# First feed-forward sublayer on TensorE: waits split by operand in the opening gate/up quarters, and warm-up transposes before the first product

A Trainium2 kernel in raw Bass, reviewed for correctness before it was run.

## The reference

~~~python
import jax
import jax.numpy as jnp
from jax import lax
import numpy as np
D_MODEL = 1024
BATCH = 1
SEQ = 256
DEPTH = 2
D_FF = 2816
A_HEADS = 8
A_KV_HEADS = 2
A_HEAD_DIM = 64
WINDOW = 128
A_BLOCK = 128
B_HEADS = 4
B_KEY_DIM = 128
B_VAL_DIM = 128
B_CHUNK = 64
C_HEADS = 16
C_Q_RANK = 256
C_KV_RANK = 256
C_NOPE = 64
C_ROPE = 32
C_V = 64
C_QBLOCK = 128
ROPE_THETA = 10000.0
LN_EPS = 1e-5
RMS_EPS = 1e-6
DEEPNORM_ALPHA = (2 * DEPTH) ** 0.25
DEEPNORM_BETA = (8 * DEPTH) ** -0.25
N_EVEN = (DEPTH + 1) // 2
N_ODD = DEPTH // 2
N_SUB = 3
A_Q_W = A_HEADS * A_HEAD_DIM
A_KV_W = A_KV_HEADS * A_HEAD_DIM
B_K_W = B_HEADS * B_KEY_DIM
B_V_W = B_HEADS * B_VAL_DIM
HYB_SPLITS = (A_Q_W, A_KV_W, A_KV_W, B_K_W, B_K_W, B_K_W, B_V_W, B_V_W)
HYB_IN = sum(HYB_SPLITS)
HYB_OUT = A_Q_W + B_V_W
MLA_DOWN = C_Q_RANK + C_KV_RANK + C_ROPE
F32 = jnp.float32
kernel_name = 'hybrid_swa_hgrn2_mla_macaron_deepnorm_adaln'
def layer_norm(x, g, b):
    xf = x.astype(F32)
    mu = jnp.mean(xf, -1, keepdims=True)
    var = jnp.mean(jnp.square(xf - mu), -1, keepdims=True)
    return ((xf - mu) * lax.rsqrt(var + LN_EPS) * g + b).astype(x.dtype)
def rms_norm(x, w):
    xf = x.astype(F32)
    return (xf * lax.rsqrt(jnp.mean(xf * xf, -1, keepdims=True) + RMS_EPS) * w).astype(x.dtype)
def swiglu(h, w_gate, w_up, w_down):
    return (jax.nn.silu(h @ w_gate) * (h @ w_up)) @ w_down
def rope(x, pos):
    half = x.shape[-1] // 2
    freqs = ROPE_THETA ** (-jnp.arange(half, dtype=F32) / half)
    ang = pos.astype(F32)[..., None] * freqs
    ang = ang.reshape(ang.shape[:2] + (1,) * (x.ndim - 3) + (half,))
    cos, sin = jnp.cos(ang), jnp.sin(ang)
    x1, x2 = x[..., :half].astype(F32), x[..., half:].astype(F32)
    return jnp.concatenate([x1 * cos - x2 * sin, x1 * sin + x2 * cos], -1).astype(x.dtype)
def alibi_slopes(n):
    return 2.0 ** (-8.0 * jnp.arange(1, n + 1, dtype=F32) / n)
def window_attention(q, k, v, pos, sink):
    bsz, seq = q.shape[:2]
    nb = seq // A_BLOCK
    grp = A_HEADS // A_KV_HEADS
    def band(t):
        tp = jnp.pad(t, [(0, 0), (A_BLOCK, A_BLOCK)] + [(0, 0)] * (t.ndim - 2))
        tb = tp.reshape((bsz, nb + 2, A_BLOCK) + t.shape[2:])
        return jnp.concatenate([tb[:, :-2], tb[:, 1:-1], tb[:, 2:]], axis=2)
    kb, vb, pk = band(k), band(v), band(pos)
    qb = q.reshape(bsz, nb, A_BLOCK, A_KV_HEADS, grp, A_HEAD_DIM)
    pq = pos.reshape(bsz, nb, A_BLOCK)
    s = jnp.einsum('bnqhgd,bnkhd->bnhgqk', qb, kb).astype(F32) * (A_HEAD_DIM ** -0.5)
    qi = jnp.arange(A_BLOCK)[:, None] + A_BLOCK
    ki = jnp.arange(3 * A_BLOCK)[None, :]
    abs_k = jnp.arange(nb)[:, None, None] * A_BLOCK + ki[None] - A_BLOCK
    valid = (jnp.abs(qi - ki) <= WINDOW)[None] & (abs_k >= 0) & (abs_k < seq)
    dist = jnp.abs(pq[..., :, None] - pk[..., None, :]).astype(F32)
    slopes = alibi_slopes(A_HEADS).reshape(A_KV_HEADS, grp)[None, None, :, :, None, None]
    s = s - slopes * dist[:, :, None, None]
    s = jnp.where(valid[None, :, None, None], s, -jnp.inf)
    sink_l = sink.astype(F32).reshape(A_KV_HEADS, grp)[None, None, :, :, None, None]
    m = jnp.maximum(jnp.max(s, -1, keepdims=True), sink_l)
    p = jnp.exp(s - m)
    p = p / (jnp.sum(p, -1, keepdims=True) + jnp.exp(sink_l - m))
    o = jnp.einsum('bnhgqk,bnkhd->bnqhgd', p.astype(v.dtype), vb)
    return o.reshape(bsz, seq, A_Q_W)
def hgrn2_scan(q, k, v, logf):
    bsz, nh, seq, dk = q.shape
    dv = v.shape[-1]
    n = seq // B_CHUNK
    q, k, logf = [t.reshape(bsz, nh, n, B_CHUNK, dk) for t in (q, k, logf)]
    v = v.reshape(bsz, nh, n, B_CHUNK, dv)
    b = jnp.cumsum(logf, axis=3)
    b_mid = b[:, :, :, B_CHUNK // 2 - 1:B_CHUNK // 2]
    b_end = b[:, :, :, -1:]
    a = jnp.einsum('bhnck,bhnsk->bhncs', q * jnp.exp(b - b_mid), k * jnp.exp(b_mid - b))
    tri = jnp.tril(jnp.ones((B_CHUNK, B_CHUNK), bool))
    o_intra = jnp.einsum('bhncs,bhnsv->bhncv', jnp.where(tri, a, 0.0), v)
    d_state = jnp.einsum('bhnck,bhncv->bhnkv', k * jnp.exp(b_end - b), v)
    decay = jnp.exp(b_end[:, :, :, 0])
    def step(s_prev, inp):
        dec, ds = inp
        return dec[..., None] * s_prev + ds, s_prev
    _, s0 = lax.scan(step, jnp.zeros((bsz, nh, dk, dv), q.dtype),
                     (jnp.moveaxis(decay, 2, 0), jnp.moveaxis(d_state, 2, 0)))
    s0 = jnp.moveaxis(s0, 0, 2)
    o_inter = jnp.einsum('bhnck,bhnkv->bhncv', q * jnp.exp(b), s0)
    return (o_intra + o_inter).reshape(bsz, nh, seq, dv)
def hgrn2_bidir(hq, hff, hfb, hi, hg, lb, norm_w):
    bsz, seq = hq.shape[:2]
    def heads(t, d):
        return t.reshape(bsz, seq, B_HEADS, d).transpose(0, 2, 1, 3).astype(F32)
    q = jax.nn.silu(heads(hq, B_KEY_DIM))
    v = heads(hi, B_VAL_DIM)
    lbh = lb.astype(F32).reshape(B_HEADS, 1, B_KEY_DIM)
    def gates(hf):
        f = lbh + (1.0 - lbh) * jax.nn.sigmoid(heads(hf, B_KEY_DIM))
        return 1.0 - f, jnp.log(f)
    k_f, g_f = gates(hff)
    k_b, g_b = gates(hfb)
    flip = lambda t: jnp.flip(t, axis=2)
    o = hgrn2_scan(q, k_f, v, g_f) + flip(hgrn2_scan(flip(q), flip(k_b), flip(v), flip(g_b)))
    o = rms_norm(o, norm_w[:, None, :])
    o = o.transpose(0, 2, 1, 3).reshape(bsz, seq, B_V_W).astype(hg.dtype)
    return o * jax.nn.silu(hg)
def hybrid_mixer(h, pos, w_in, w_out, sink, lb, norm_w):
    bsz, seq, _ = h.shape
    offs = [int(o) for o in np.cumsum(HYB_SPLITS)[:-1]]
    aq, ak, av, bq, bff, bfb, bi, bg = jnp.split(h @ w_in, offs, axis=-1)
    o_a = window_attention(aq.reshape(bsz, seq, A_HEADS, A_HEAD_DIM),
                           ak.reshape(bsz, seq, A_KV_HEADS, A_HEAD_DIM),
                           av.reshape(bsz, seq, A_KV_HEADS, A_HEAD_DIM), pos, sink)
    o_b = hgrn2_bidir(bq, bff, bfb, bi, bg, lb, norm_w)
    return jnp.concatenate([o_a, o_b], axis=-1) @ w_out
def mla(h, pos, w_down, q_norm, kv_norm, w_uq, w_ukv, w_out):
    bsz, seq, _ = h.shape
    cq, ckv, kr = jnp.split(h @ w_down, [C_Q_RANK, C_Q_RANK + C_KV_RANK], axis=-1)
    q = (rms_norm(cq, q_norm) @ w_uq).reshape(bsz, seq, C_HEADS, C_NOPE + C_ROPE)
    q_nope, q_rope = q[..., :C_NOPE], rope(q[..., C_NOPE:], pos)
    kv = (rms_norm(ckv, kv_norm) @ w_ukv).reshape(bsz, seq, C_HEADS, C_NOPE + C_V)
    k_nope, v = kv[..., :C_NOPE], kv[..., C_NOPE:]
    k_rope = rope(kr, pos)
    scale = (C_NOPE + C_ROPE) ** -0.5
    nq = seq // C_QBLOCK
    qn_b = q_nope.reshape(bsz, nq, C_QBLOCK, C_HEADS, C_NOPE).swapaxes(0, 1)
    qr_b = q_rope.reshape(bsz, nq, C_QBLOCK, C_HEADS, C_ROPE).swapaxes(0, 1)
    def block(args):
        qn_i, qr_i = args
        s = (jnp.einsum('bqhd,bkhd->bhqk', qn_i, k_nope)
             + jnp.einsum('bqhr,bkr->bhqk', qr_i, k_rope)).astype(F32) * scale
        p = jax.nn.softmax(s, axis=-1).astype(v.dtype)
        return jnp.einsum('bhqk,bkhd->bqhd', p, v)
    o = lax.map(block, (qn_b, qr_b))
    return o.swapaxes(0, 1).reshape(bsz, seq, C_HEADS * C_V) @ w_out
def modulated_sublayer(x, mod, g, b, fn, res_w):
    shift, scale, gate = mod[:, 0, None, :], mod[:, 1, None, :], mod[:, 2, None, :]
    y = fn(x * (1.0 + scale) + shift)
    return layer_norm(DEEPNORM_ALPHA * x + res_w * (1.0 + gate) * y, g, b)
def setup_inputs(seed: int = 0) -> dict:
    key = jax.random.key(seed)
    ks = jax.random.split(key, 24)
    nrm = lambda k, shape, s: jax.random.normal(k, shape, F32) * s
    d = D_MODEL
    return {
        'x': nrm(ks[0], (BATCH, SEQ, d), 1.0),
        'c': nrm(ks[1], (BATCH, d), 1.0),
        'positions': jnp.broadcast_to(jnp.arange(SEQ, dtype=jnp.int32), (BATCH, SEQ)),
        'ada_w': nrm(ks[2], (DEPTH, d, N_SUB * 3 * d), 0.1 * d ** -0.5),
        'ada_b': nrm(ks[3], (DEPTH, N_SUB * 3 * d), 0.01),
        'ln_g': 1.0 + nrm(ks[4], (DEPTH, N_SUB, d), 0.01),
        'ln_b': nrm(ks[5], (DEPTH, N_SUB, d), 0.01),
        'ffn_w_gate': nrm(ks[6], (DEPTH, 2, d, D_FF), d ** -0.5),
        'ffn_w_up': nrm(ks[7], (DEPTH, 2, d, D_FF), d ** -0.5),
        'ffn_w_down': nrm(ks[8], (DEPTH, 2, D_FF, d), DEEPNORM_BETA * D_FF ** -0.5),
        'hyb_w_in': nrm(ks[9], (N_EVEN, d, HYB_IN), d ** -0.5),
        'hyb_w_out': nrm(ks[10], (N_EVEN, HYB_OUT, d), DEEPNORM_BETA * HYB_OUT ** -0.5),
        'attn_sink': nrm(ks[11], (N_EVEN, A_HEADS), 0.5),
        'hgrn_lb_logits': nrm(ks[12], (DEPTH + 1, B_K_W), 0.1),
        'hgrn_norm_w': 1.0 + nrm(ks[13], (N_EVEN, B_HEADS, B_VAL_DIM), 0.01),
        'mla_w_down': nrm(ks[14], (N_ODD, d, MLA_DOWN), d ** -0.5),
        'mla_q_norm': 1.0 + nrm(ks[15], (N_ODD, C_Q_RANK), 0.01),
        'mla_kv_norm': 1.0 + nrm(ks[16], (N_ODD, C_KV_RANK), 0.01),
        'mla_w_uq': nrm(ks[17], (N_ODD, C_Q_RANK, C_HEADS * (C_NOPE + C_ROPE)), C_Q_RANK ** -0.5),
        'mla_w_ukv': nrm(ks[18], (N_ODD, C_KV_RANK, C_HEADS * (C_NOPE + C_V)), C_KV_RANK ** -0.5),
        'mla_w_out': nrm(ks[19], (N_ODD, C_HEADS * C_V, d), DEEPNORM_BETA * (C_HEADS * C_V) ** -0.5),
    }
def reference(x, c, positions, ada_w, ada_b, ln_g, ln_b, ffn_w_gate, ffn_w_up, ffn_w_down,
              hyb_w_in, hyb_w_out, attn_sink, hgrn_lb_logits, hgrn_norm_w,
              mla_w_down, mla_q_norm, mla_kv_norm, mla_w_uq, mla_w_ukv, mla_w_out):
    bsz = x.shape[0]
    cond = jax.nn.silu(c)
    lb_all = jnp.cumsum(jax.nn.softmax(hgrn_lb_logits.astype(F32), axis=0), axis=0)
    for layer in range(DEPTH):
        mod = (cond @ ada_w[layer] + ada_b[layer]).reshape(bsz, N_SUB, 3, D_MODEL)
        ffn_pre = lambda h, l=layer: swiglu(h, ffn_w_gate[l, 0], ffn_w_up[l, 0], ffn_w_down[l, 0])
        ffn_post = lambda h, l=layer: swiglu(h, ffn_w_gate[l, 1], ffn_w_up[l, 1], ffn_w_down[l, 1])
        if layer % 2 == 0:
            e = layer // 2
            mixer = lambda h, e=e, l=layer: hybrid_mixer(h, positions, hyb_w_in[e], hyb_w_out[e],
                                                         attn_sink[e], lb_all[l], hgrn_norm_w[e])
        else:
            o = layer // 2
            mixer = lambda h, o=o: mla(h, positions, mla_w_down[o], mla_q_norm[o], mla_kv_norm[o],
                                       mla_w_uq[o], mla_w_ukv[o], mla_w_out[o])
        x = modulated_sublayer(x, mod[:, 0], ln_g[layer, 0], ln_b[layer, 0], ffn_pre, 0.5)
        x = modulated_sublayer(x, mod[:, 1], ln_g[layer, 1], ln_b[layer, 1], mixer, 1.0)
        x = modulated_sublayer(x, mod[:, 2], ln_g[layer, 2], ln_b[layer, 2], ffn_post, 0.5)
    return x
_drawn_inputs = setup_inputs
def setup_inputs(seed=0):
    import zlib
    import numpy as np
    out = dict(_drawn_inputs(seed))
    spreads = {}
    factors = {'ada_b': 6.899,
     'attn_sink': 8.0,
     'hgrn_lb_logits': 8.0,
     'hgrn_norm_w': 8.0,
     'mla_q_norm': 8.0,
     'mla_kv_norm': 8.0}
    for name, (base, spread) in spreads.items():
        noise = np.random.default_rng([zlib.crc32(name.encode()), seed]).standard_normal(out[name].shape)
        drawn = base * np.exp(spread * noise) if base else spread * noise
        out[name] = jnp.asarray(drawn.astype(out[name].dtype))
    for name, factor in factors.items():
        out[name] = (out[name] * factor).astype(out[name].dtype)
    return out
~~~

## The kernel before

This version passed the check below.

Parts that the change does not touch are left out, as marked.

~~~python
import math
from contextlib import ExitStack
import numpy as np
import concourse.bass as bass
from concourse import mybir
F32 = mybir.dt.float32
F32R = mybir.dt.float32r
I32 = mybir.dt.int32
ALU = mybir.AluOpType
ACT = mybir.ActivationFunctionType
AX = mybir.AxisListType
P = 128
D = 1024
SEQ = 256
DFF = 2816
KD = D // P
NT = SEQ // P
CW = 256
NCH = DFF // CW
DEPTH = 2
N_SUB = 3
ALPHA = (2 * DEPTH) ** 0.25
LN_EPS = 1e-5
RMS_EPS = 1e-6
TWO_PI = (6.28125, 0.001935005187988281, 3.019916033e-07)
RING = 6
RAW = 3
SLOT = 2048
ADA_RING = 6
PIECES = KD * 3
HEAD = 2 * KD
def build(nc, A, out):
# ... lines 33 to 38 left out
    ALL_SLOTS = base[-1]
    ffn_units = [2 * NCH * sum(k == "ffn" for k, _, _ in subs[:s]) for s in range(len(subs) + 1)]
    with ExitStack() as ctx:
        def sb(name, shape, dt=F32):
            return ctx.enter_context(nc.sbuf_tensor(name, shape, dt))
        def sem(name):
            return ctx.enter_context(nc.semaphore(name))
# ... lines 46 to 137 left out
        gate_dram = nc.dram_tensor("gate_scratch", (6, D), F32, kind="Internal").ap()
        banks = [ctx.enter_context(nc.psum_tensor(f"bank{i}", [P, 512], F32)) for i in range(8)]
        Y = [[banks[0], banks[1]], [banks[2], banks[3]]]
        G = [banks[4], banks[5]]
        T = [banks[6], banks[7]]
        raw_full = [sem(f"raw_full{i}") for i in range(RAW)]
        hi_ready = sem("hi_ready")
        lo_ready = [sem(f"lo_ready{i}") for i in range(RING)]
        slot_free = [sem(f"slot_free{i}") for i in range(RING)]
# ... lines 147 to 156 left out
        raw_ahead = [sem(f"raw_ahead{j}") for j in (7, 8)]
        hi_half = sem("hi_half")
        lo_half = sem("lo_half")
        head_tr = sem("head_tr")
        head_f = sem("head_f")
        head_hi = sem("head_hi")
        head_h = sem("head_h")
        head_full = [sem(f"head_full{a}") for a in range(HEAD)]
        gate_col_ready = sem("gate_col_ready")
# ... lines 166 to 192 left out
        hf_dve = sem("hf_dve")
        h_hi_ready = sem("h_hi_ready")
        h_ready = sem("h_ready")
        pool_step = sem("pool_step")
        ln_rows_in = sem("ln_rows_in")
# ... lines 198 to 212 left out
        s_max = sem("s_max")
        s_exp = sem("s_exp")
        p_tr = sem("p_tr")
        pT_ready = sem("pT_ready")
        pv_done = sem("pv_done")
        o_att = sem("o_att")
        sink_ready = sem("sink_ready")
        logf_ready = sem("logf_ready")
        mid_ready = sem("mid_ready")
        hexp_ready = sem("hexp_ready")
        end_ready = sem("end_ready")
        k_ready = sem("k_ready")
        hg_ready = sem("hg_ready")
        unit_ready = sem("unit_ready")
        hA_zero = sem("hA_zero")
        hA_done = sem("hA_done")
        hA_ready = sem("hA_ready")
        ho_done = sem("ho_done")
        sq_ready = sem("sq_ready")
        ms_ready = sem("ms_ready")
        rms_ready = sem("rms_ready")
        ho_ready = sem("ho_ready")
        o_tr = sem("o_tr")
        o_hi = sem("o_hi")
        o_ready = sem("o_ready")
        mla_in = sem("mla_in")
        rden_ready = sem("rden_ready")
        freq_ready = sem("freq_ready")
        angle_ready = sem("angle_ready")
        rot_ready = sem("rot_ready")
        kr_done = sem("kr_done")
        q_rot = sem("q_rot")
        qk4_tr = sem("qk4_tr")
        qk4_ready = sem("qk4_ready")
        c_ready = sem("c_ready")
        c_tr = sem("c_tr")
        c_out = sem("c_out")
        c_hi = sem("c_hi")
        cT_ready = sem("cT_ready")
        STAGE_PIECES = {0: (HEAD, 56), 2: (64, 100), 3: (100, 136), 5: (136, 144)}
        GATES_IN = {0: (0, 1), 2: (2, 3), 3: (4,), 5: (5,)}
        UNITS = [(c, t) for c in range(NCH - 2) for t in range(NT)] + \
            [(c, t) for t in range(NT) for c in range(NCH - 2, NCH)]
        FIRST_UNITS = [(c, t) for t in range(NT) for c in range(3)] + UNITS[6:]
        BACK = 6
        LAST = len(UNITS) - 1
        MIDDLE = 9
        def pieces_done(n):
            return n - sum(a < n for a in COLUMN)
        COLUMN = (1,)
        MIX_PIECES = range(56, 64)
        def ring_no(a):
            return a - len(MIX_PIECES) if a >= MIX_PIECES.stop else a
        head_raw = [arena[:, n:n + D] for n in (7168, 8192, 9216)] + [gate_row[:, :]]
        head_raw += [m_o[:, h, :] for h in range(2)] + ada_raw
        head_raw += head_raw[0:4]
        def first_block(t, k):
            n = (2 * t + k % 2) * P
            return T[1][:, n:n + P]
        APART = 6
        def raw_of(j):
            return m_o.rearrange("p t n -> p (t n)") if j == APART else w_raw[:, j % RAW, :]
        def units_of(s):
            return FIRST_UNITS if s == 0 else UNITS
        def unit_bank(s, i):
            if s == 0 and i < BACK:
                return (Y[0][0], Y[0][1], Y[1][0], Y[1][1], G[0], G[1])[i]
            return G[i % 2]
        def up_slot(s, c, k):
            if s == 0 and c < 3:
                return c + 3 * (k // 4)
            return base[s] + 3 * c + k // 4
        def down_slot(s, c):
            if s == 0 and c < 3:
                return 6 + c
            return base[s] + 3 * c + 2
        def early_third(s):
            return subs[s][0] in ("hyb", "mla")
        def mid_slots(i):
            c, t = UNITS[i]
            if i == 0 or i > 17:
                return []
            return [3 * (c + 1) + 2 if t else 3 * (c + 1)]
        def end_slots(i):
            c, t = UNITS[i]
            if i < 17:
                return [] if t else [3 * (c + 1) + 1] if i else [3, 4]
            return {17: [30, 31], 18: [32], 19: [33]}.get(i, [])
        def pieces_of(s):
            if s not in STAGE_PIECES:
                return {}
            a, end = STAGE_PIECES[s]
# ... lines 305 to 317 left out
        HG = [(512, 256), (2304, 512), (768, 512), (1280, 512), (1792, 512), (0, 512), (2816, 512)]
        HG_SLOT = [0, 1, 3, 5, 7, 9, 11]
        HG_T = (2, 3, 4, 5)
        PIECE_BANK = (0, 1) * 6 + (0, 0)
        PIECE = [(0, 0), (1, 0), (0, 1), (1, 1)] + [(g, m) for g in range(2, 7) for m in range(2)]
        HOUT = 13
        FREES = {("proj", 3): 0, ("kT", 0): 2, ("proj", 6): 4, ("proj", 8): 6, ("A", 0): 8, ("A", 2): 10, ("A", 6): 12}
# ... lines 325 to 358 left out
        OWIN = (0, 3)
        M_SLOT = {"uq": 3, "ukv": 4}
        M_CQ = 288
        MOUT = 11
        A0, P0, O0, R0 = 8, 14, 4, 2
        MLA_SCALE = 96 ** -0.5
# ... lines 365 to 418 left out
        M_KEYS = {0: 3, 2: 4, 4: 7, 6: 8, 8: 11, 10: 15, 14: 16}
# ... lines 420 to 433 left out
        M_FIRST = (0, M_CQ)
# ... lines 435 to 465 left out
        ENTRY_ACT = (0, 2, 3)
        ENTRY_DVE = (1,)
        SECOND_ACT = (0, 3, 4)
        SECOND_DVE = (1, 2, 6)
# ... lines 470 to 480 left out
        def _(sp):
# ... lines 482 to 517 left out
            def first_half(q, c):
                j, h = 3 * (q // 2) + c, q % 2
                if j >= RAW and h == 0:
                    sp.wait_ge(lo_half, j - RAW + 1)
                elif j >= RAW:
                    sp.wait_ge(lo_ready[j - RAW], 1)
# ... lines 524 to 537 left out
            for s, (kind, l, half) in enumerate(subs):
                if kind == "ffn":
# ... lines 540 to 547 left out
                    if s == 0:
# ... lines 549 to 553 left out
                        for j in (7, 8):
                            sp.wait_ge(lo_half, j - 2)
                            load_half(j, 0, SLOT // 2, raw_ahead[j - 7])
                        for j in (7, 8):
# ... lines 558 to 727 left out
        def _(act):
            def split_hi(j0, parts=(0, 1)):
# ... lines 730 to 732 left out
                if parts == (1,):
                    nc.scalar.activation(w_hi[:, j0 % RING, n // 2:n], raw_of(j0)[:, n // 2:n], ACT.Copy).then_inc(hi_ready, 1)
                    return
                if j0 == APART:
# ... lines 737 to 741 left out
                if j0 >= RING:
# ... lines 743 to 745 left out
                    else:
                        act.wait_ge(slot_free[old % RING], sum(not free_by_piece(j) for j in range(old % RING, old + 1, RING)))
                if parts == (0,):
                    nc.scalar.activation(w_hi[:, j0 % RING, 0:n // 2], raw_of(j0)[:, 0:n // 2], ACT.Copy)
                    return
                nc.scalar.activation(w_hi[:, j0 % RING, 0:n], raw_of(j0)[:, 0:n], ACT.Copy).then_inc(hi_ready, 1)
            def enter(s):
                act.wait_ge(n_tr, 2 * s + 3)
                act.wait_ge(mods_ready, s)
                act.wait_ge(h_ready, 8 * s)
                own, other = entry_count(ENTRY_ACT, SECOND_ACT, s, 0), entry_count(ENTRY_DVE, SECOND_DVE, s, 0)
                for q in range(4):
# ... lines 758 to 769 left out
                    nc.scalar.activation(hT_hi[:, 2 * q:2 * q + 2, 0:P],
                                         scratch[:, q * 256:q * 256 + 256].rearrange("p (k n) -> p k n", k=2), ACT.Copy)\
                        .then_inc(h_hi_ready, 1)
            def second_hi(s, ks):
                c = slice(ks[0] * P, (ks[-1] + 1) * P)
                return nc.scalar.activation(hT_hi[:, ks[0]:ks[-1] + 1, P:2 * P],
                                            scratch[:, c].rearrange("p (k n) -> p k n", k=len(ks)), ACT.Copy)
            def second_own(s, ks):
                for k in ks:
                    op = nc.scalar.activation(scratch[:, k * P:(k + 1) * P], second_block(s, k), ACT.Identity,
                                              bias=mod_B[:, s, k:k + 1], scale=mod_G[:, s, k:k + 1])
                op.then_inc(hf_act, 1)
            def enter_first_half(s):
                own, other = entry_count(ENTRY_ACT, SECOND_ACT, s, 1), entry_count(ENTRY_DVE, SECOND_DVE, s, 1)
                act.wait_ge(e_tr, 4 * (s - 1) + 1)
                act.wait_ge(h_ready, 8 * s + 4)
                second_own(s, (0,))
                act.wait_ge(hf_act, own + 1)
                second_hi(s, (0,)).then_inc(e_hi, 1)
                act.wait_ge(hf_dve, other + 1)
                second_hi(s, (1,)).then_inc(h_hi_ready, 1)
                act.wait_ge(e_tr, 4 * (s - 1) + 2)
                second_own(s, (3,))
                act.wait_ge(hf_act, own + 2)
                act.wait_ge(hf_dve, other + 2)
                second_hi(s, (2, 3)).then_inc(h_hi_ready, 1)
            def enter_second_half(s):
                own, other = entry_count(ENTRY_ACT, SECOND_ACT, s, 1), entry_count(ENTRY_DVE, SECOND_DVE, s, 1)
                act.wait_ge(e_tr, 4 * (s - 1) + 3)
                second_own(s, (4, 5))
                act.wait_ge(hf_act, own + 3)
                second_hi(s, (4, 5)).then_inc(h_hi_ready, 1)
                act.wait_ge(hf_dve, other + 3)
                second_hi(s, (6, 7)).then_inc(h_hi_ready, 1)
            def attention_exp(m):
                act.wait_ge(s_max, m + 1)
# ... lines 806 to 817 left out
            def split_hi_half(q, c):
# ... lines 819 to 823 left out
                part = slice(h * SLOT // 2, (h + 1) * SLOT // 2)
                nc.scalar.activation(w_hi[:, j, part], w_raw[:, j % RAW, part], ACT.Copy).then_inc((hi_half, hi_ready)[h], 1)
            for q in range(4):
                split_hi_half(q, 0)
# ... lines 828 to 836 left out
                for t in range(NT):
# ... lines 838 to 845 left out
                    if q < 3:
                        op.then_inc(head_hi, 1)
                    else:
                        op.then_inc(h_hi_ready, 4)
                    if q < 2 and t == 0:
                        split_hi_half(q, 1)
                split_hi_half(q, 2)
            for s, (kind, _, _) in enumerate(subs):
                if kind == "ffn":
                    def silu(i):
                        act.wait_ge(gu_done, ffn_units[s] + i + 1)
                        if s == 0 and 2 <= i < BACK:
                            act.wait_ge(hid_ready, i - 1)
                        nc.scalar.activation(sg[:, i % 2, :], unit_bank(s, i)[:, 0:CW], ACT.Silu).then_inc(silu_done, 1)
                    def take_hi(i):
                        act.wait_ge(hid_tr, ffn_units[s] + i + 1)
# ... lines 862 to 894 left out
                if kind == "mla":
                    for stage, m in mla_plan():
# ... lines 897 to 907 left out
                        elif stage in ("kv_out", "cq_out"):
# ... lines 909 to 911 left out
                            bank, width = mla_bank(piece, (0, t)), (M_CQ, 256)[v]
                            nc.scalar.activation(c_nat[:, t, M_FIRST[v]:M_FIRST[v] + width], bank[:, 0:width], ACT.Copy)                                .then_inc(c_out, 1)
                            nc.scalar.activation(bank[:, 256:512] if v else cq_square[t], bank[:, 0:256], ACT.Square,
                                                 accum_out=ssq[:, 2 * t + v:2 * t + v + 1]).then_inc(proj_read, 1)
# ... lines 916 to 1066 left out
        def _(dve):
            step = Count(dve, dve_step)
            def split_lo(j0, parts=(0, 1)):
                if j0 >= ALL_SLOTS:
                    return
                dve.wait_ge(hi_ready, j0 + 1)
                n = slot_size(j0)
                c = slice(parts[0] * n // 2, (parts[-1] + 1) * n // 2)
# ... lines 1075 to 1098 left out
            def entry_blocks(s):
                dve.wait_ge(n_tr, 2 * s + 4)
                dve.wait_ge(h_ready, 8 * s)
                dve.wait_ge(mods_ready, s)
                for k in (2, 3):
                    op = nc.vector.tensor_scalar(scratch[:, k * P:(k + 1) * P], entry_banks(s)[1][:, turned(k)],
                                                 mod_G[:, s, k:k + 1], mod_B[:, s, k:k + 1], ALU.mult, ALU.add)
                op.then_inc(hf_dve, 1)
            def second_own(s, ks):
                for k in ks:
                    op = nc.vector.tensor_scalar(scratch[:, k * P:(k + 1) * P], second_block(s, k),
# ... lines 1110 to 1115 left out
            def entry_lo(s, t, q):
                dve.wait_ge(h_hi_ready, 4 * (2 * s + t) + q + 1)
                ks = slice(2 * q, 2 * q + 2)
                nc.vector.tensor_tensor(hT_lo[:, ks, t * P:(t + 1) * P],
                                        scratch[:, q * 256:q * 256 + 256].rearrange("p (k n) -> p k n", k=2),
                                        hT_hi[:, ks, t * P:(t + 1) * P].bitcast(F32), ALU.subtract).then_inc(h_ready, 1)
            def enter_first_half(s):
                dve.wait_ge(e_tr, 4 * (s - 1) + 1)
                dve.wait_ge(h_ready, 8 * s + 4)
                second_own(s, (1,))
                dve.wait_ge(e_tr, 4 * (s - 1) + 2)
                second_own(s, (2,))
                dve.wait_ge(e_hi, s)
                second_lo(s, 0).then_inc(h_first, 1)
                dve.wait_ge(h_hi_ready, 8 * s + 5)
                second_lo(s, 1).then_inc(h_ready, 1)
                entry_lo(s, 1, 1)
            def enter_second_half(s):
# ... lines 1134 to 1173 left out
            def split_lo_half(q, c):
                j, h = 3 * (q // 2) + c, q % 2
                dve.wait_ge((hi_half, hi_ready)[h], j + 1)
                part = slice(h * SLOT // 2, (h + 1) * SLOT // 2)
                nc.vector.tensor_tensor(w_lo[:, j, part], w_raw[:, j % RAW, part], w_hi[:, j, part].bitcast(F32), ALU.subtract)\
                    .then_inc((lo_half, lo_ready[j])[h], 1)
            def mods(s):
                dve.wait_ge(piece_done, pieces_done(s * PIECES + HEAD))
# ... lines 1182 to 1200 left out
            def residual(s):
                dve.wait_ge(y_ready, 2 * s + 1)
                dve.wait_ge(gate_ready, 16 * (s + 1))
                if s > 0:
                    dve.wait_ge(x_ready, 2 * s - 1)
                dve.wait_ge(h_ready, 4 * (2 * s + 2))
                for half in range(2):
                    c = slice(half * 512, half * 512 + 512)
# ... lines 1209 to 1451 left out
            def mla(s):
                for stage, m in mla_vector_plan():
# ... lines 1454 to 1523 left out
                    elif stage == "S":
# ... lines 1525 to 1528 left out
                        nc.vector.tensor_reduce(neg_max[:, b, :], banks[2 + b][:, :].rearrange("p (a n) -> p a n", a=2),
                                                AX.X, ALU.max, negate=True).then_inc(s_max, 1)
                    elif stage == "P":
                        dve.wait_ge(p_tr, A0 + m + 1)
# ... lines 1533 to 1539 left out
                    elif stage == "owin":
                        t, half = m
                        out_lo(O0 + 2 * half + t, 4 * half, banks[6 + t], t)
            def out_lo(n, k0, bank, t):
                dve.wait_ge(o_hi, n + 1)
                hi = hT_hi[:, k0:k0 + 4, t * P:(t + 1) * P]
# ... lines 1546 to 1549 left out
            for q in range(4):
# ... lines 1551 to 1554 left out
                for t in range(NT):
                    area = (scratch, scratch2)[t]
                    if q < 3:
                        dve.wait_ge(head_hi, 2 * q + t + 1)
                    else:
                        dve.wait_ge(h_hi_ready, 4 * t + 4)
                    op = nc.vector.tensor_tensor(hT_lo[:, 2 * q:2 * q + 2, t * P:(t + 1) * P],
                                                 area[:, 2 * q * P:(2 * q + 2) * P].rearrange("p (k n) -> p k n", k=2),
                                                 hT_hi[:, 2 * q:2 * q + 2, t * P:(t + 1) * P].bitcast(F32), ALU.subtract)
                    if q < 3:
                        op.then_inc(head_h, 1)
                    else:
                        op.then_inc(h_ready, 4)
                    split_lo_half(q, 1 + t)
            for s, (kind, _, _) in enumerate(subs):
# ... lines 1570 to 1661 left out
        def _(pe):
# ... lines 1663 to 1679 left out
            def entered(s, t, k):
                if (t, k) == (1, 0):
                    pe.wait_ge(h_first, s)
                elif t == 1 and k == 1:
                    pe.wait_ge(h_ready, 8 * s + 5)
                elif k % 2 == 0:
                    pe.wait_ge(h_ready, 4 * (2 * s + t) + k // 2 + 1)
            def product(dst, a_hi, a_lo, b_hi, b_lo, start, stop, before=None):
                mm = nc.tensor.matmul(dst, a_hi, b_hi, start=start, stop=False)
                if before is not None:
                    mm.then_inc(before, 1)
                nc.tensor.matmul(dst, a_lo, b_hi, start=False, stop=False)
                return nc.tensor.matmul(dst, a_hi, b_lo, start=False, stop=stop)
            def slot_wait(j0):
                pe.wait_ge(lo_ready[j0 % RING], j0 // RING + 1)
            def freed(j0):
# ... lines 1696 to 1698 left out
            def out_project(s, i, t, slots, rows, inputs, qs=(0, 1), between=None):
                j0 = base[s] + slots + i
                if qs[0] == 0:
                    if i in inputs:
                        pe.wait_ge(o_ready, inputs[i])
                    if t == 0:
                        slot_wait(j0)
                def part(q, half):
                    k, w = 2 * rows[i] + q, slice(q * D + half * 512, q * D + half * 512 + 512)
# ... lines 1708 to 1727 left out
            def mla(s):
                for stage, m in mla_plan():
# ... lines 1730 to 1733 left out
                    elif stage in ("kv", "cq"):
# ... lines 1735 to 1737 left out
                        for k in range(KD):
# ... lines 1739 to 1745 left out
                            if t == 0 and at == 0:
                                slot_wait(j0)
                            w, tok = slice(at * width, (at + 1) * width), slice(t * P, (t + 1) * P)
                            mm = product(bank[:, 0:width], hT_hi[:, k, tok], hT_lo[:, k, tok],
# ... lines 1750 to 1752 left out
                    elif stage in M_SLOT:
# ... lines 1754 to 1765 left out
                        if t == 0:
                            slot_wait(j0)
                        for k in range(2):
                            w, tok = slice(k * width, (k + 1) * width), slice(t * P, (t + 1) * P)
# ... lines 1770 to 1846 left out
            def hybrid(s):
                for stage, m in hybrid_plan():
# ... lines 1849 to 1856 left out
                    elif stage == "proj":
                        g, t = PIECE[m]
                        width = HG[g][1]
                        per = SLOT // width
                        bank = banks[PIECE_BANK[m]]
                        if m > 1:
                            pe.wait_ge(proj_read, m if m == 13 else m - 1)
                        if g in HG_T:
                            for h in range(2):
                                for k in range(KD):
                                    j0 = base[s] + HG_SLOT[g] + k // per
                                    if t == 0 and h == 0 and k % per == 0:
                                        slot_wait(j0)
                                    w = slice(k % per * width + t * 256 + h * P, k % per * width + t * 256 + (h + 1) * P)
                                    mm = product(bank[:, h * SEQ:(h + 1) * SEQ], w_hi[:, j0 % RING, w], w_lo[:, j0 % RING, w],
                                                 hT_hi[:, k, :], hT_lo[:, k, :], k == 0, k == KD - 1,
                                                 frees if h == 0 and k == 0 else None)
                                    if t == 1 and h == 1 and k == per - 1:
                                        mm.then_inc(freed(j0), 1)
                        else:
                            for k in range(KD):
# ... lines 1878 to 1882 left out
                                elif (g, t) == (1, 0) and k == 6:
                                    slot_wait(j0)
                                elif t == 0 and k % per == 0:
                                    slot_wait(j0)
                                if (g, t) == (1, 0) and k == KD - 1:
                                    enter_second(s, 0)
                                w = slice(k % per * width, (k % per + 1) * width)
                                tok = slice(t * P, (t + 1) * P)
                                mm = product(bank[:, 0:width], hT_hi[:, k, tok], hT_lo[:, k, tok], w_hi[:, j0 % RING, w],
                                             w_lo[:, j0 % RING, w], k == 0, k == KD - 1, frees if k == 0 else None)
                                if t == 1 and k % per == per - 1 and k < KD - 1:
                                    mm.then_inc(freed(j0), 1)
                        mm.then_inc(proj_done, 1)
                    elif stage == "kT":
                        pe.wait_ge(proj_read, 3)
                        for g in range(2):
                            for t in range(NT):
                                mm = nc.tensor.transpose(banks[6][:, g * SEQ + t * P:g * SEQ + (t + 1) * P],
                                                         k_dup[:, t, g, :], ident[:, :])
                                if frees is not None and g == 0 and t == 0:
                                    mm.then_inc(frees, 1)
                        mm.then_inc(qk_tr, 1)
                    elif stage == "A":
# ... lines 1906 to 1908 left out
                        def block_of(rows, cols, keys, qs):
                            return nc.tensor.matmul(banks[5][rows, cols], keys, qs, start=True, stop=True)
                        first, second = slice(0, 64), slice(64, 128)
                        kend = [f_cum[m // 4][:, m % 4, 64 * c:64 * c + 64] for c in range(4)]
                        qdec = [e_dec[b][:, 64 * c:64 * c + 64] for c in range(4)]
                        for t in range(NT):
                            c = slice(t * P, (t + 1) * P)
                            mm = block_of(slice(0, P), c, e_neg[b][:, c], e_mid[b][:, c])
                            if frees is not None and t == 0:
                                mm.then_inc(frees, 1)
                        if m < 4:
                            block_of(first, slice(64, 128), kend[0], qdec[1])
# ... lines 1921 to 1931 left out
                    elif stage == "O":
# ... lines 1933 to 1937 left out
                        for t, part, src in ((0, diag[0], 0), (1, diag[1], 1), (1 - d, far, d)):
                            mm = nc.tensor.matmul(banks[6 + t][:, c], part, hv[:, src, c], start=m == 0 and part is not far,
                                                  stop=False, skip_group_check=True)
                        mm.then_inc(ho_done, 1)
                    elif stage == "S":
# ... lines 1943 to 1948 left out
                        for a in range(2):
                            r = slice(64 * a, 64 * a + 64)
                            mm = nc.tensor.matmul(banks[2 + a][:, 0:SEQ],
                                                  qT[r, p, t * P:(t + 1) * P], kT[r, p // 2, :], start=True, stop=True)
                        mm.then_inc(s_done, 1)
                    elif stage == "P":
# ... lines 1955 to 1957 left out
                        for a in range(2):
                            for kt in range(NT):
                                c = (2 * a + kt) * P
                                mm = nc.tensor.transpose(banks[4][:, c:c + P], win_s[:, b, a, kt * P:(kt + 1) * P],
                                                         ident[:, :])
                        mm.then_inc(p_tr, 1)
                    elif stage == "V":
# ... lines 1965 to 1968 left out
                        for a in range(2):
                            for kt in range(NT):
                                c = (2 * a + kt) * P
                                mm = nc.tensor.matmul(banks[1][:, a * 64:a * 64 + 64], win_pT[:, m % 2, c:c + P],
                                                      va[:, kt, p // 2 * 64:p // 2 * 64 + 64],
                                                      start=kt == 0, stop=kt == 1)
                        mm.then_inc(pv_done, 1)
                    elif stage == "hnorm":
                        pe.wait_ge(ho_ready, m + 1)
                        for k in range(4):
                            mm = nc.tensor.transpose(banks[6 + m][:, k * P:(k + 1) * P], h_nat[:, m, k * P:(k + 1) * P],
                                                     ident[:, :])
                        mm.then_inc(o_tr, 1)
                    elif stage == "owin":
                        pe.wait_ge(o_att, 4 * m + 4)
                        if m == 0:
                            pe.wait_ge(hA_ready, 8)
                        else:
                            pe.wait_ge(s_max, 8)
                        for k in range(4):
                            mm = nc.tensor.transpose(banks[(5, 2)[m]][:, k * P:(k + 1) * P], o_win[:, m, k * P:(k + 1) * P],
                                                     ident[:, :])
                        mm.then_inc(o_tr, 1)
                    elif stage == "out":
                        i, t, *q = m
                        if m == (0, 0):
                            pe.wait_ge(proj_read, 14)
                        out_project(s, i, t, HOUT, range(4), {0: OWIN[t] + 1, 2: t + 2}, q or (0, 1),
                                    (lambda: enter(s + 1)) if m == (3, 1) else None)
            def enter_first(q, t):
                if q == 0:
                    pe.wait_ge(x_in[t], 16)
                else:
                    pe.wait_ge(x_rest[t], 16)
                    if t == 0:
                        pe.wait_ge(head_f, 2 * q)
                for k in (2 * q, 2 * q + 1):
                    mm = nc.tensor.transpose(first_block(t, k), x[:, t, k * P:(k + 1) * P], ident[:, :])
                if q < 3:
                    mm.then_inc(head_tr, 1)
                else:
                    mm.then_inc(n_tr, 2)
            def column():
                pe.wait_ge(cond_col, 1)
                pe.wait_ge(head_full[1], 16)
                for j in range(KD):
                    mm = nc.tensor.matmul(T[0][:, 0:1], head_raw[1][:, j * P:(j + 1) * P], cond[:, j:j + 1],
                                          start=j == 0, stop=j == KD - 1)
                mm.then_inc(piece_col, 1)
            def up_quarter(q, i, frees=None):
                c, t = FIRST_UNITS[i]
                j0 = up_slot(0, c, 2 * q)
                if c == 0:
                    if q < 3:
                        pe.wait_ge(head_h, 2 * q + t + 1)
                    else:
                        pe.wait_ge(h_ready, 4 * t + 4)
                if t == 0:
                    if q % 2 == 0:
                        pe.wait_ge(lo_half, j0 + 1)
                    else:
                        slot_wait(j0)
                for k in (2 * q, 2 * q + 1):
                    w = slice((k % 4) * 512, (k % 4 + 1) * 512)
                    tok = slice(t * P, (t + 1) * P)
                    mm = product(unit_bank(0, i)[:, :], hT_hi[:, k, tok], hT_lo[:, k, tok], w_hi[:, j0, w], w_lo[:, j0, w],
                                 k == 0, k == KD - 1, frees if k == 2 * q else None)
                if q == 1 and t == 1:
                    mm.then_inc(freed(j0), 1)
                if q == 3:
                    mm.then_inc(gu_done, 1)
            pe.wait_ge(ident_ready, 3)
            pe.wait_ge(cond_in, 16)
            for half in range(2):
                mm = nc.tensor.matmul(G[half][:, :], scratch[0:1, 0:P], spare_row[0:1, half * 512:half * 512 + 512],
                                      start=True, stop=True)
            mm.then_inc(cond_spread, 1)
            enter_first(0, 0)
            column()
            enter_first(0, 1)
            for s, (kind, _, _) in enumerate(subs):
                if kind == "ffn":
                    def up(i):
                        c, t = UNITS[i]
                        for k in range(KD):
                            j0 = base[s] + 3 * c + k // 4
                            if c == 0:
                                if i == 0 and k == KD - 1:
                                    enter_second(s, 0)
                                elif i == 1 and k == 4:
                                    turn(0)
                                entered(s, t, k)
                            elif k == 0:
                                pe.wait_ge(hid_ready, ffn_units[s] + i - 1)
                            if k % 4 == 0 and t == 0:
                                slot_wait(j0)
                            w = slice((k % 4) * 512, (k % 4 + 1) * 512)
                            tok = slice(t * P, (t + 1) * P)
                            mm = product(G[i % 2][:, :], hT_hi[:, k, tok], hT_lo[:, k, tok],
                                         w_hi[:, j0 % RING, w], w_lo[:, j0 % RING, w], k == 0, k == KD - 1,
                                         owed(s) if i == 0 and k == 0 else None)
                            if k == 3 and t == 1:
                                mm.then_inc(freed(j0), 1)
                        mm.then_inc(gu_done, 1)
                    def turn(i):
                        pe.wait_ge(hid_ready, ffn_units[s] + i + 1)
                        for q in range(2):
                            mm = nc.tensor.transpose(T[i % 2][:, q * P:(q + 1) * P], hid[:, i % 2, q * P:(q + 1) * P],
                                                     ident[:, :])
                        mm.then_inc(hid_tr, 1)
                    def down(i, halves=(0, 1), frees=None):
                        c, t = units_of(s)[i]
                        j0 = down_slot(s, c)
                        if halves[0] == 0:
                            pe.wait_ge(fT_ready, ffn_units[s] + i + 1)
                            if t == 0:
                                slot_wait(j0)
                        for half in halves:
                            for q in range(2):
                                w = slice(q * D + half * 512, q * D + half * 512 + 512)
                                mm = product(Y[t][half][:, :], fT_hi[:, i % 2, q * P:(q + 1) * P],
                                             fT_lo[:, i % 2, q * P:(q + 1) * P], w_hi[:, j0 % RING, w],
                                             w_lo[:, j0 % RING, w], c == 0 and q == 0, c == NCH - 1 and q == 1,
                                             frees if half == 0 and q == 0 else None)
                            if i == LAST and half == 0:
                                mm.then_inc(y_half, 1)
# ... lines 2095 to 2102 left out
                    if s == 0:
# ... lines 2104 to 2114 left out
                        for i in range(BACK - 1):
                            turn(i + 1)
                            down(i, frees=freed(5) if i == 0 else None)
                    else:
                        up(0)
                        enter_second(s, 1)
                    for i in range(BACK - 1 if s == 0 else 0, LAST):
# ... lines 2122 to 2124 left out
                        if i < LAST - 1:
                            down(i, frees=second_half(i + 1))
                    down(LAST - 1, (0,), second_half(LAST))
                    turn(LAST)
# ... lines 2129 to 2136 left out
_INS = ["x", "c", "positions", "ada_w", "ln_g", "ln_b", "attn_sink", "hgrn_norm_w", "mla_q_norm", "mla_kv_norm", "cols", "w"]
# ... lines 2138 to 2183 left out
def kernel(**inputs):
# ... lines 2185 to 2187 left out
    from concourse.bass_utils import run_bass_kernel_spmd as _run
    nc = _bacc.Bacc("TRN2", target_bir_lowering=False, num_devices=1, dynamic_dma_scratch_size=8192)
    arrays, aps = {}, {}
    inputs = _laid_out(inputs)
    for name in _INS:
        a = _np.ascontiguousarray(inputs[name])
        arrays[f"in_{name}_dram"] = a
        aps[name] = nc.dram_tensor(f"in_{name}_dram", a.shape, _mybir.dt.from_np(a.dtype), kind="ExternalInput").ap()
    out = nc.dram_tensor("out_0_dram", (1, SEQ, D), F32, kind="ExternalOutput").ap()
# ... lines 2197 to 2200 left out
~~~

## The change

The opening gate/up products of sublayer 0 should start as soon as the rounded high parts of the input and the weights exist, without waiting for the residual low parts. `up_quarter` therefore issues its matmuls in three passes, high×high, high×low weights and low input×high, and each pass waits only for what it reads. Eleven transposes of the identity into an unused part of `T[0]` are meant to keep TensorE busy beforehand, so that its clock is up when the products begin.

~~~diff
--- before.py
+++ after.py
@@ -254,8 +254,9 @@
         UNITS = [(c, t) for c in range(NCH - 2) for t in range(NT)] + \
             [(c, t) for t in range(NT) for c in range(NCH - 2, NCH)]
         FIRST_UNITS = [(c, t) for t in range(NT) for c in range(3)] + UNITS[6:]
         BACK = 6
+        WARM = 11
         LAST = len(UNITS) - 1
         MIDDLE = 9
         def pieces_done(n):
             return n - sum(a < n for a in COLUMN)
@@ -2017,23 +2018,48 @@
                 mm.then_inc(piece_col, 1)
             def up_quarter(q, i, frees=None):
                 c, t = FIRST_UNITS[i]
                 j0 = up_slot(0, c, 2 * q)
+                ks, tok, bank = (2 * q, 2 * q + 1), slice(t * P, (t + 1) * P), unit_bank(0, i)[:, :]
+                def of(k):
+                    return slice((k % 4) * 512, (k % 4 + 1) * 512)
+                def high():
+                    if c == 0:
+                        if q < 3:
+                            pe.wait_ge(head_hi, 2 * q + t + 1)
+                        else:
+                            pe.wait_ge(h_hi_ready, 4 * t + 4)
+                    if t == 0:
+                        pe.wait_ge((hi_half, hi_ready)[q % 2], j0 + 1)
+                    for k in ks:
+                        mm = nc.tensor.matmul(bank, hT_hi[:, k, tok], w_hi[:, j0, of(k)], start=k == 0, stop=False)
+                        if frees is not None and k == ks[0]:
+                            mm.then_inc(frees, 1)
+                def low_weights(last):
+                    if t == 0:
+                        if q % 2 == 0:
+                            pe.wait_ge(lo_half, j0 + 1)
+                        else:
+                            slot_wait(j0)
+                    for k in ks:
+                        mm = nc.tensor.matmul(bank, hT_hi[:, k, tok], w_lo[:, j0, of(k)], start=False, stop=last and k == KD - 1)
+                    return mm
+                def low_input(last):
+                    if c == 0:
+                        if q < 3:
+                            pe.wait_ge(head_h, 2 * q + t + 1)
+                        else:
+                            pe.wait_ge(h_ready, 4 * t + 4)
+                    for k in ks:
+                        mm = nc.tensor.matmul(bank, hT_lo[:, k, tok], w_hi[:, j0, of(k)], start=False, stop=last and k == KD - 1)
+                    return mm
+                high()
                 if c == 0:
-                    if q < 3:
-                        pe.wait_ge(head_h, 2 * q + t + 1)
-                    else:
-                        pe.wait_ge(h_ready, 4 * t + 4)
-                if t == 0:
-                    if q % 2 == 0:
-                        pe.wait_ge(lo_half, j0 + 1)
-                    else:
-                        slot_wait(j0)
-                for k in (2 * q, 2 * q + 1):
-                    w = slice((k % 4) * 512, (k % 4 + 1) * 512)
-                    tok = slice(t * P, (t + 1) * P)
-                    mm = product(unit_bank(0, i)[:, :], hT_hi[:, k, tok], hT_lo[:, k, tok], w_hi[:, j0, w], w_lo[:, j0, w],
-                                 k == 0, k == KD - 1, frees if k == 2 * q else None)
+                    low_weights(False)
+                    mm = low_input(True)
+                else:
+                    low_input(False)
+                    mm = low_weights(True)
                 if q == 1 and t == 1:
                     mm.then_inc(freed(j0), 1)
                 if q == 3:
                     mm.then_inc(gu_done, 1)
@@ -2045,8 +2071,10 @@
             mm.then_inc(cond_spread, 1)
             enter_first(0, 0)
             column()
             enter_first(0, 1)
+            for _ in range(WARM):
+                nc.tensor.transpose(T[0][:, 2 * P:3 * P], ident[:, :], ident[:, :])
             for s, (kind, _, _) in enumerate(subs):
                 if kind == "ffn":
                     def up(i):
                         c, t = UNITS[i]
~~~

## The check

The check is the build for the chip, then a run in the instruction-level simulator with its race detector on. The run must end, and the outputs must be finite and agree with the reference within bounds. The ways it can end:

A. it passes
B. a data race: two accesses to the same memory (SBUF, PSUM or DRAM) that nothing orders, a PSUM bank conflict among them
C. a semaphore race: a wait that different increments can meet, or an increment or clear that is not ordered with a wait and can change what the wait sees
D. deadlock or hang: instructions wait on each other for ever, whether the build finds the cycle, the simulator stops, or the run times out
E. NaN or inf turns up in an output or on the way
F. wrong values: finite, but they differ from the reference by more than the check allows
G. a read of memory that was never written or still holds another tile's data, or an access out of bounds
H. the build refuses the kernel: no space, an operand or instruction that the hardware rules do not allow, or a check of the builder such as low-precision accumulation
I. the chip stops the program with an error

## The review, before the run

**Operands and flags.** The old `product` computed a_hi·b_hi, a_lo·b_hi and a_hi·b_lo. The new passes are `hT_hi·w_hi`, `hT_hi·w_lo` and `hT_lo·w_hi` over the same slices, so the same terms are summed in another order. `start=k == 0` is true once per bank, on the first matmul of quarter 0. `stop` falls on k = 7 of whichever pass runs last: `low_input(True)` for c = 0, `low_weights(True)` otherwise. The six units sit in six different banks, so no start clears another open group.

**Input high parts.** ScalarE increments `head_hi` once per (q, t) for q < 3. The value after (q, t) is 2q+t+1, exactly the new PE wait, with a maximum of 6. For q = 3 it adds 4 to `h_hi_ready` per t, and PE waits for 4 and then 8. VectorE already used these thresholds before reading the same `hT_hi` slices, so they cover the whole write.

**Weight high parts.** `split_hi_half(q, c)` increments `(hi_half, hi_ready)[h]` with j = 3·(q//2)+c. PE waits on `(hi_half, hi_ready)[q % 2]` for j0+1, and `up_slot(0, c, 2q)` gives the same c+3·(q//2). Quarters 0 and 2 wait for 1..3 and 4..6 on `hi_half`; quarters 1 and 3 wait likewise on `hi_ready`. `split_lo_half` waits on identical values. Full coverage of a slot's high parts comes from the earlier even quarter's wait and the odd quarter's own wait together.

**Skipped waits.** Units with c = 1 or 2 skip the input waits. The c = 0 unit of the same t and q precedes them in PE order and has passed both `head_hi` and `head_h`. Units with t = 1 skip the weight waits, which the t = 0 unit of the same c has passed. This is the old arrangement.

**Low parts.** `lo_half`/`slot_wait` now guards only `w_lo`, and `head_h`/`h_ready` only `hT_lo`. Each wait still stands before its first reader.

**Releases.** `frees` still rides on the first high×high matmul, as `before` did. `freed(j0)` and `gu_done` ride on the `mm` returned by the last pass. PE matmuls complete in program order, so no slot is released early.

**Deadlock.** Each high wait is a prerequisite of the VectorE work that PE awaited before. No increment moved behind a new wait of any other kind, and the warm-up adds none.

**Warm-up, the place that deserves least trust.** It writes `T[0][:, 2 * P:3 * P]`, columns 256..383 of bank 6, with no wait on the consumer of `column()`.
- That consumer reads column 0, so the bytes are disjoint.
- The column group closed with `stop=j == KD - 1` on the same engine. Clearing written bits does not clear data, so the result survives.
- The later `turn(0)` uses columns 0..255.
- `ident` is ready through `ident_ready >= 3`, and dtypes match the other FP32 transposes.
- Rewriting one region eleven times happens in PE order, and nothing reads it.

**Bank sharing.** The Trainium skill's PSUM page says engines collide per bank and quadrant even at different columns, so an overlap with the column reader would be a hardware concern. The passing version already has this pattern. `enter_first(q, 1)` writes columns 256..511 of `T[1]` without waiting for the reader of columns 0..255; only t = 0 waits on `head_f`. If the detector flagged unordered accesses to disjoint columns of a bank, that version should have failed. The remaining doubt is an access to bank 6 in the omitted head code.

**Numerics and build.** Reordered FP32 accumulation changes only rounding. Closures capture values that are fixed per call, and both low helpers return `mm`.

Chances: A 87%, B 6%, C 1%, D 2%, E 0.5%, F 1.5%, G 0.5%, H 1%, I 0.5%.

Forecast: A

## The result

The version failed with a data race.

~~~text
PsumBankConflict: PSUM bank conflict (core 0): DVE READ(bank6) and the earlier PE WRITE(bank6) both use PSUM bank 6, partitions 0-31, and nothing orders them: the earlier instruction is PE instruction #25 and engine DVE is only synchronized with PE instructions through #12. Two engines may not access one 2048-byte PSUM bank within the same 32-partition quadrant at the same time, reads included and whether or not their bytes overlap (here partitions 0-127 on PE and 0-127 on DVE): the bank is one single-ported RAM per partition and the hardware does not arbitrate. On trn2 the NEFF runs to completion and NRT reports TRAINIUM_NC_ERROR_TYPE_PSUM_COLLISION (NRT_EXEC_COMPLETED_WITH_ERR, code 1004), a colliding read can return corrupted data and a colliding Activation or DVE write is mostly dropped; measured for every pairing of a PE write, an Activation read or write and a DVE read or write in one block, clean across quadrants and across banks. Order the two with a semaphore wait, or put them on different banks. (neuron-cc's scheduler fences such pairs, in a pass concourse does not run; Tile serializes the accesses to each PSUM bank.)
Prior Instruction I-4686 :  PE Matmult out=[dt.float32@bank6_set+256:[[512, 128], [1, 128]]] in=[dt.float32@ident_set:[[128, 128], [1, 128]], dt.float32@ident_set:[[128, 128], [1, 128]]] start_tensor_calc=True stop_tensor_calc=True is_transpose=True tile_size=(128, 128) tile_position=(0, 0) 
Current Instruction I-2529 : DVE TensorScalarPtr wait:S[piece_col]>=1 out=[dt.float32@mod_G_set:[[48, 128], [1, 1]]] in=[dt.float32@bank6_set:[[512, 128], [1, 1]], 1, dt.float32@cols_set+109:[[260, 128], [1, 1]]] op0=AluOpType.add reverse0=False op1=AluOpType.add reverse1=False apply_transpose=False is_tensor_scalar_addr=False is_scalar_tensor_tensor=True is_tensor_tensor_scan=False negate_second_output=False 
~~~

## The repair

A later version passed the same check. Against the failing version:

~~~diff
--- before.py
+++ after.py
@@ -2067,19 +2067,19 @@
             pe.wait_ge(cond_in, 16)
             for half in range(2):
                 mm = nc.tensor.matmul(G[half][:, :], scratch[0:1, 0:P], spare_row[0:1, half * 512:half * 512 + 512],
                                       start=True, stop=True)
             mm.then_inc(cond_spread, 1)
             enter_first(0, 0)
             column()
             enter_first(0, 1)
             for _ in range(WARM):
-                nc.tensor.transpose(T[0][:, 2 * P:3 * P], ident[:, :], ident[:, :])
+                nc.tensor.transpose(Y[0][0][:, 0:P], ident[:, :], ident[:, :])
             for s, (kind, _, _) in enumerate(subs):
                 if kind == "ffn":
                     def up(i):
                         c, t = UNITS[i]
                         for k in range(KD):
                             j0 = base[s] + 3 * c + k // 4
                             if c == 0:
                                 if i == 0 and k == KD - 1:
                                     enter_second(s, 0)
~~~

## Why

**The fault.** PE runs these three calls in order:

`enter_first(0, 0)`, `column()`, `enter_first(0, 1)`

The change then adds a loop of `WARM = 11`:

`nc.tensor.transpose(T[0][:, 2 * P:3 * P], ident[:, :], ident[:, :])`

`T` is `[banks[6], banks[7]]`, so these transposes write bank 6 from column 256. `column()` has just put its result in `T[0][:, 0:1]`, column 0 of the same bank, and signalled it with `mm.then_inc(piece_col, 1)`. VectorE waits for that signal and then reads the column.

The signal orders `column()` before the read. Nothing orders the read before the warm-up. Between `column()` and the loop PE waits only on `x_in[1]`, inside `enter_first(0, 1)`, and that says nothing about VectorE.

**The message, counted out.** In the printed code PE issues 2 spread matmuls, 2 transposes in `enter_first(0, 0)` and 8 matmuls in `column()`, which makes 12. Two transposes in `enter_first(0, 1)` bring it to 14, and eleven warm-up transposes bring it to 25.

With one number per matmul or transpose, starting at 1, #12 is the matmul that carries `piece_col`, and #25 is the last warm-up transpose. The message says exactly this: the DVE instruction has `wait:S[piece_col]>=1`, DVE is synchronized "through #12", and the earlier write is "PE instruction #25". The operands agree too. The PE output is `bank6_set+256`, 128 wide, with both inputs `ident_set`; the DVE input is one element per partition at the start of bank 6, and its output goes to `mod_G_set`.

The bytes are disjoint, but the rule is per bank and 32-partition quadrant. Both instructions cover partitions 0-127, so they meet in all four quadrants.

**The repair.** It changes one line: the destination becomes `Y[0][0][:, 0:P]`, which is bank 0. In sublayer 0, `unit_bank(0, 0)` is that bank. By the shown code its next user is PE itself, in `up_quarter(0, 0)`, whose call is among the lines left out. The first matmul there has `start=k == 0` and is 512 columns wide, so it overwrites whatever the transposes left.

The first shown reader from another engine is ScalarE's `silu(0)`, behind `act.wait_ge(gu_done, ffn_units[s] + i + 1)`. For the opening units PE raises `gu_done` in quarter 3 of `up_quarter`, after the warm-up. Every warm-up write is thus ordered before the first foreign access that is shown for the bank. As far as the shown code goes, this cures the conflict; it does not merely hide it from the checker.

The three-pass `up_quarter` has nothing to do with the failure. It is untouched in the repaired version, which passed. `WARM` is unchanged as well.

**Not settled.** The VectorE source line is among those left out; the tool message stands in for it. It is also not shown why the earlier version's transposes into the two halves of `T[1]` raise no conflict. One explanation that would fit is that their readers wait for both token halves before reading. A PE wait on a signal sent after the column read would also give an order (not run), but it would hold PE back.

## On a chip

Yes, it could do harm there. "PSUM — Partial Sum Buffer" of the Trainium skill reports that a TensorE write overlapping a VectorE read in one bank and quadrant raises `PSUM_COLLISION` even at disjoint columns, that the run ends with status 1004, and that colliding reads mostly return wrong data, less of it for smaller footprints. Here the read is one column, and wrong data would go into `mod_G`. Whether the two overlap in a given run depends on timing, and no chip run is shown.

## The review in hindsight

The review found the place. It called the warm-up "the place that deserves least trust", saw that it has "no wait on the consumer of `column()`", and cited the per-bank rule. It then argued the danger away and forecast A, with B at 6%.

The step that went wrong is "The passing version already has this pattern", followed by "that version should have failed". That took for granted that the readers of `T[1]` columns 0..255 may run while `enter_first(q, 1)` writes columns 256..511. Nothing shown says when those readers start. If they wait for both halves, the old pattern is ordered and proves nothing about the detector. A wait on `head_f` only at `t == 0` fits that reading just as well.

The shown code was enough without the analogy: a signal out on `piece_col`, only a DMA wait on `x_in[1]` afterwards, then PE writes to bank 6 again. That "the bytes are disjoint" is no defence under the rule that the review itself went on to cite.

Its clearing of `up_quarter` was right; that code is unchanged in the version that passed.

## What to carry to other kernels

When filler work such as warm-up matmuls is added, treat its output as a real write to a whole PSUM bank on every quadrant it covers. Ask which other engine may still be reading or writing that bank, at any column. A semaphore from producer to consumer does not order the producer's next write after the consumer's read. When choosing a target bank, check that every earlier access to it by another engine is ordered before the filler, that no accumulation group is open in it, that the same engine's next use overwrites what the filler left, and that other engines wait for a later signal from that engine before touching it.
